# A change to a kernel

A Trainium2 kernel in raw Bass. Each change is traced through the code before it is run; then its result is given, and at the end why.

## The inputs

From the reference program:

~~~python
D_MODEL = 1024
BATCH = 1
SEQ = 256
DEPTH = 2
CHUNK = 64
Q_BLOCK = 128
PLE_DIM = 256
MLA_HEADS = 4
MLA_NOPE = 64
MLA_ROPE = 32
MLA_V = 64
MLA_Q_RANK = 192
MLA_KV_RANK = 128
ROPE_THETA = 10000.0
DIFF_HEADS = 4
DIFF_QK = 64
DIFF_V = 2 * DIFF_QK
SB_HEADS = 4
SB_D = 64
REL_BUCKETS = 32
REL_MAX_DIST = 128
N_EXPERTS = 16
N_GROUPS = 4
EXPERTS_PER_GROUP = N_EXPERTS // N_GROUPS
TOP_K = 2
D_EXPERT = 512
MLA_IN = MLA_Q_RANK + MLA_KV_RANK + MLA_ROPE
DIFF_IN = 2 * DIFF_HEADS * 2 * DIFF_QK + DIFF_HEADS * DIFF_V
SB_IN = 3 * SB_HEADS * SB_D
D_IN = MLA_IN + DIFF_IN + SB_IN
D_MIX = MLA_HEADS * MLA_V + DIFF_HEADS * DIFF_V + SB_HEADS * SB_D
DEEPNORM_ALPHA = (2 * DEPTH) ** 0.25
DEEPNORM_BETA = (8 * DEPTH) ** -0.25
EPS = 1e-5
NEG_INF = -1e30
N_META = 16
GRID_W = 64
BLOCK = 128
FRONT_PAD = BLOCK - N_META
EPS_2 = 1e-6
D_FF = 4 * D_MODEL
A_HEADS = 4
A_DK = 128
A_DV = 128
A_CHUNK = 64
A_CONV = 5
A_QKW = A_HEADS * A_DK
A_VW = A_HEADS * A_DV
B_HEADS = 8
B_KV = 2
def setup_inputs(seed=0):
    out = dict(first_inputs(seed))
    for name, value in second_inputs(seed + 1).items():
        if name != "x":
            out[name + "_2"] = value
    return out
def setup_inputs(seed=0):
    import zlib
    import numpy as np
    out = dict(_drawn_inputs(seed))
    spreads = {}
    factors = {'mla_q_norm': 8.0,
     'mla_kv_norm': 4.355,
     'attn_norm_g_2': 3.746,
     'a_out_norm_g_2': 6.909,
     'b_q_norm_g_2': 8.0,
     'b_k_norm_g_2': 8.0,
     'b_sink_2': 8.0,
     'c_q_norm_g_2': 8.0,
     'c_k_norm_g_2': 8.0}
    for name, (base, spread) in spreads.items():
        noise = np.random.default_rng([zlib.crc32(name.encode()), seed]).standard_normal(out[name].shape)
        drawn = base * np.exp(spread * noise) if base else spread * noise
        out[name] = __import__('jax').numpy.asarray(drawn.astype(out[name].dtype))
    for name, factor in factors.items():
        out[name] = (out[name] * factor).astype(out[name].dtype)
    return out
~~~

## The kernel

This version passes the check below. Parts that the changes do not touch are left out, as marked.

~~~python
import concourse.bass as bass
from concourse import mybir
from contextlib import ExitStack
import numpy as np
import math
F32 = mybir.dt.float32
F32R = mybir.dt.float32r
I32 = mybir.dt.int32
ALU = mybir.AluOpType
ACT = mybir.ActivationFunctionType
AX = mybir.AxisListType
P = 128
DM = 1024
KC = DM // P
S = 256
# ... lines 16 to 49 left out
N_META, GRID_W, LEVELS = 16, 64, 7
NT2 = NT + 1
LT = S + N_META
# ... lines 53 to 62 left out
CONV_IN = LT + A_CONV - 1
# ... lines 64 to 70 left out
def const_tables():
# ... lines 72 to 81 left out
    add("ident", np.eye(P))
# ... lines 83 to 89 left out
    add("t5_edge", np.array([e for _, e in edges], np.float32))
# ... lines 91 to 94 left out
    first = n
# ... lines 96 to 113 left out
    for name, fn in (("ax_cos", np.cos), ("ax_sin", np.sin)):
        a = np.zeros((NT2, P, axis), np.float32)
        a.reshape(NT2 * P, axis)[:LT] = fn(ang)
        add(name, a.transpose(1, 0, 2).reshape(P, NT2 * axis))
    return np.concatenate(parts, 1).astype(np.float32), at, first, cut
CONST, CAT, CONST1, CONST2 = const_tables()
EDGE_BUCKETS = [b for b, _ in sorted(T5_EDGES, key=lambda x: x[1])]
NSLOT = 6
SLOT_W = 4096
def program(nc, A, out):
    ctx = ExitStack()
    with ctx:
# ... lines 126 to 132 left out
        ps = ctx.enter_context(nc.psum_tensor("ps", [P, 8, 512], F32))
        ring, ring_r = sb_pair("ring", NSLOT * SLOT_W)
        consts = sb("consts", CONST1)
# ... lines 136 to 149 left out
        def C(name):
            a, n = CAT[name]
            if a < CONST1:
                return consts[:, a:a + n]
            return ln_par[:, a - CONST1:a - CONST1 + n] if a < CONST2 else bias_t[:, a - CONST2:a - CONST2 + n]
        ident = C("ident")
# ... lines 156 to 240 left out
        uT = hT_t[:, :].rearrange("p (k s) -> p k s", s=LT)
# ... lines 242 to 245 left out
        tzT = view(7920, A_H * LT, pat="p (c s) -> p c s", c=A_H)
        tqb = view(9456, NT2 * B_QW, pat="p (t n) -> p t n", t=NT2)
        tkvb = view(10992, NT2 * KVB, pat="p (t n) -> p t n", t=NT2)
        cacc = view(11808, 8 * LT, pat="p (c s) -> p c s", c=8)
# ... lines 250 to 272 left out
        qpT = work(0, 4 * LT, pat="p (h s) -> p h s", h=4)
        kpT = work(1088, LT)
        w_prob = [work(a, 4 * LT, pat="p (h w) -> p h w", h=4) for a in (1408, 2496, 6656)]
# ... lines 276 to 282 left out
        cKT = view(8960, C_KV * LT, pat="p (h s) -> p h s", h=C_KV)
        c_prob = [view(a, 4 * LT, pat="p (h w) -> p h w", h=4) for a in (9504, 10592, 3584)]
        c_pT = [v.rearrange("p (b h q) -> p b h q", b=3, h=4) for v in (view(11680, 3 * 512), y_t[:, 0:3 * 512])]
        rl = [view(i * 1088, 4 * LT, pat="p (f s) -> p f s", f=4) for i in range(2)]
        fh = [view(2176 + i * 1088, 4 * LT, pat="p (f s) -> p f s", f=4) for i in range(2)]
        fh_lo = [view(2176 + i * 1088, 4 * LT, of=arena_r, pat="p (f s) -> p f s", f=4) for i in range(2)]
        fh_hi = [view(8704 + i * 1088, 4 * LT, of=arena_r, pat="p (f s) -> p f s", f=4) for i in range(2)]
        uT_hi = view(6528, KC * LT, of=arena_r, pat="p (k s) -> p k s", k=KC)
        uT_lo = hT_r[:, :].rearrange("p (k s) -> p k s", s=LT)
# ... lines 292 to 300 left out
        accT = view(4352, KC * LT, pat="p (c s) -> p c s", c=KC)
# ... lines 302 to 379 left out
        pT_mm, pT_ev = sem("pT_mm"), sem("pT_ev")
# ... lines 381 to 426 left out
        FF_N = [LT, S]
        FF_CHUNKS = D_FF // 512
        FF_UNITS = [8 * FF_CHUNKS * L for L in range(DEPTH)]
        def ff_steps(eng, step):
            step(0, 0, first=True)
# ... lines 432 to 473 left out
        def _(sp):
            sp.dma_start(consts[:, :], A["consts"][:, 0:CONST1]).then_inc(const_load, 16)
# ... lines 476 to 481 left out
            for l in range(DEPTH):
# ... lines 483 to 510 left out
                def expert_loads(R, r, first):
                    with sp.Fori(first, MOE_TURNS) as i:
# ... lines 513 to 522 left out
                sp.wait_ge(crowd_ready, l + 1)
                crowded = sp.value_load(crowd[0:1, 0:1].bitcast(I32), min_val=0, max_val=1)
                with sp.If(crowded == 1):
                    with sp.Fori(1, ROUNDS) as r:
                        expert_loads(r + l * ROUNDS, r, 0)
                    sp.wait_ge(dn_mm, NE * ROUNDS * (l + 1))
                with sp.Else():
                    for n in range(NSLOT):
                        sp.wait_ge(slot_full[n], fullm(l, n) + 16 * (MOE_TURNS - 1))
                        sp.sem_inc(slot_full[n], 16 * MOE_TURNS * (ROUNDS - 1))
            def cols_of(name, c0, n):
                return A[name].rearrange("(k p) n -> p k n", p=P)[:, :, c0:c0 + n]
            ab_cols = [0, A_W, 2 * A_W, 3 * A_W, 4 * A_W + BA]
            for i, c0 in enumerate(ab_cols):
                wait_last_experts(DEPTH - 1, i)
                sp.dma_start(slot(i, KC), cols_of("w_in_ab", c0, 512)).then_inc(slot_full[i], 16)
            wait_last_experts(DEPTH - 1, 5)
            w5 = ring[:, 5 * SLOT_W:5 * SLOT_W + KC * KVB].rearrange("p (k n) -> p k n", n=KVB)
            sp.dma_start(w5[:, :, 0:BA], cols_of("w_in_ab", 4 * A_W, BA)).then_inc(slot_full[5], 16)
            sp.dma_start(w5[:, :, BA:KVB], cols_of("w_in_ab", 4 * A_W + BA + B_QW, 2 * B_KVW)).then_inc(slot_full[5], 16)
            for half in range(2):
                sp.wait_ge(ab_mm, AB_LAST[half])
                sp.dma_start(slot(half, KC), cols_of("w_out_ab", half * 512, 512)).then_inc(slot_full[half], 16)
            def ff_load(L, j, n, d):
                if n % 2 == 0:
                    src = A["w_ff1"][L].rearrange("(k p) n -> p k n", p=P)[:, :, bass.ds(j * 512, 512)]
                    sp.dma_start(slot(2 * d, KC), src).then_inc(slot_full[2 * d], 16)
                else:
                    src = A["w_ff2"][L].rearrange("(j k p) n -> j p k n", p=P, k=4)[bass.ds(j, 1)].rearrange("j p k n -> (j p) k n")
                    sp.dma_start(slot(2 * d + 1, 4), src).then_inc(slot_full[2 * d + 1], 16)
            for L in range(DEPTH):
                if L == 0:
                    sp.wait_ge(yT_mm, NT2)
                    ff_load(L, 0 + 1, 0, 1)
                    ff_load(L, 0 + 1, 1, 1)
                    for half in range(2):
                        sp.dma_start(slot(4 + half, KC), cols_of("w_qkv_c", half * 512, 512)).then_inc(slot_full[4 + half], 16)
                    sp.wait_ge(wo_mm, 3)
                    ff_load(L, 0, 0, 0)
                    sp.wait_ge(wo_mm, 6)
                    ff_load(L, 0, 1, 0)
                else:
                    sp.wait_ge(f2_mm, 8 * 8)
                    ff_load(L, 0, 1, 0)
                    ff_load(L, 1, 0, 1)
                    ff_load(L, 1, 1, 1)
                    for half in range(2):
                        sp.wait_ge(c_mm, 2 * NT - 1 + half)
                        sp.dma_start(slot(4 + half, KC), cols_of("w_out_c", half * 512, 512)).then_inc(slot_full[4 + half], 16)
                    sp.wait_ge(c_mm, NCG)
                    ff_load(L, 0, 0, 0)
                with sp.Fori(1, FF_TURNS) as i:
                    for d in range(2):
                        sp.wait_ge(f1_mm, i * 8 + (32 * L + 4 * d - 4))
                        ff_load(L, i * 2 + d, 0, d)
                        sp.wait_ge(f2_mm, i * 16 + (64 * L + 8 * d - 8))
                        ff_load(L, i * 2 + d, 1, d)
                if L == 0:
                    sp.wait_ge(f1_mm, 4 * 7)
                    sp.dma_start(slot(0, KC), cols_of("w_qkv_c", C_QW, 2 * C_KVW)).then_inc(slot_full[0], 16)
            for t in range(NT):
                sp.wait_ge(h_ready, 6 + 6 + 4 + 2 * (t + 1))
                sp.dma_start(out[t * P:(t + 1) * P, :], h[:, t, :]).then_inc(out_done, 16)
            sp.wait_ge(out_done, 16 * NT)
        @block.gpsimd
        def _(pool):
            pool.memset(eps2, EPS2)
            pool.memset(eps1, EPS)
            pool.memset(ones[:, :], 1.0).then_inc(setup_done, 1)
        @block.tensor
        def _(pe):
            def mm(o, lhsT, rhs, a, z):
                return pe.matmul(o, lhsT, rhs, start=a, stop=z)
            def turn_tile(src, t):
                for g in (2 * t, 2 * t + 1):
                    c0 = 4 * (g % 2)
                    for j in range(4):
                        ins = pe.transpose(ps[:, g, j * P:(j + 1) * P], src[:, t, (c0 + j) * P:(c0 + j + 1) * P], ident)
                    ins.then_inc(hT_mm, 1)
            def to_feature_major(src, n):
# ... lines 603 to 608 stand in the diff
            def normed_tile_in(n, t):
                pe.wait_ge(xT_act, NT * n + t + 1)
                if t == NT - 1:
                    pe.wait_ge(xT_dve, n + 1)
            pe.wait_ge(const_load, 16)
            pe.wait_ge(setup_done, 1)
            pe.wait_ge(h_load, 16)
            for l in range(DEPTH):
                if l > 0:
                    normed_tile(2 * l - 1, 0)
                    normed_tile_in(2 * l - 1, 0)
                else:
                    to_feature_major(h, 0)
                for i, (s, j, t, n) in enumerate(U_GROUPS):
                    if l > 0 and i == 1:
                        normed_tile(2 * l - 1, 1)
                        normed_tile_in(2 * l - 1, 1)
                    if i == 0 or U_GROUPS[i - 1][0] != s:
                        pe.wait_ge(slot_full[s], full(l, s))
                    if i >= 4:
                        pe.wait_ge(u_ev, NU * l + i - 3)
                    b = 4 + i % 4
                    w = ring[:, s * SLOT_W:s * SLOT_W + KC * W_COLS[s][1]].rearrange("p (k n) -> p k n", k=KC)
                    for k in range(KC):
                        if j is None:
                            ins = mm(ps[:, b, 0:n], hT[:, k, t * P:(t + 1) * P], w[:, k, 0:n], k == 0, k == KC - 1)
                        else:
                            ins = mm(ps[:, b, 0:S], w[:, k, j * P:(j + 1) * P], hT[:, k, :], k == 0, k == KC - 1)
                    ins.then_inc(u_mm, 1)
                pe.wait_ge(mla_norm, l + 1)
                for t in range(NT):
                    pe.transpose(ps[:, 0, t * P:(t + 1) * P], cqn[:, t, 0:P], ident)
                    pe.transpose(ps[0:MLA_QR - P, 1, t * P:(t + 1) * P], cqn[:, t, P:MLA_QR], ident)
                    ins = pe.transpose(ps[:, 2, t * P:(t + 1) * P], ckn[:, t, :], ident)
                ins.then_inc(cT_mm, 1)
                pe.wait_ge(cT_ev, 3 * (l + 1))
                pe.wait_ge(mla_load, 48 * (l + 1))
                o = KC * MLA_IN
                for t in range(NT):
                    mm(ps[:, t, 0:384], cqT[:, 0, t * P:(t + 1) * P], ring[:, o:o + 384], True, False)
                    mm(ps[:, t, 0:384], cqT[0:MLA_QR - P, 1, t * P:(t + 1) * P], ring[0:MLA_QR - P, o + 384:o + 768], False, True).then_inc(mq_mm, 1)
                for t in range(NT):
                    mm(ps[:, 2 + t, :], ckT[:, t * P:(t + 1) * P], ring[:, o + 768:o + 1280], True, True).then_inc(mq_mm, 1)
                pe.wait_ge(u_ev, NU * (l + 1))
                pe.wait_ge(mla_q, l + 1)
                for t in range(NT):
                    for hd in range(MLA_H):
                        ins = pe.transpose(ps[0:MLA_QK, 4 + t, hd * P:(hd + 1) * P], qr[:, t, hd, :], ident)
                    ins.then_inc(qkT_mm, 1)
                pe.wait_ge(mla_kv, l + 1)
                for t in range(NT):
                    for hd in range(MLA_H):
                        ins = pe.transpose(ps[0:MLA_QK, 6 + t, hd * P:(hd + 1) * P], kr[:, t, hd, :], ident)
                    ins.then_inc(qkT_mm, 1)
                pe.wait_ge(qkT_ev, 4 * (l + 1))
                def probs_times_v(n, t, src, v, dvw, out_bank):
                    for b in range(t + 1):
                        for hd in range(4):
                            ins = pe.transpose(ps[:, 6 + b, hd * P:(hd + 1) * P], src[:, hd, b * P:(b + 1) * P], ident)
                    ins.then_inc(pT_mm, 1)
                    pe.wait_ge(pT_ev, n + 1)
                    for hd in range(4):
                        for b in range(t + 1):
                            ins = mm(ps[:, out_bank, hd * dvw:(hd + 1) * dvw], pT[:, b, hd, :], v(b, hd), b == 0, b == t)
                    ins.then_inc(o_mm, 1)
                for t in range(NT):
                    w = P * (t + 1)
                    for hd in range(MLA_H):
                        b, c = (0, hd * P) if t == 0 else (1 + hd // 2, (hd % 2) * S)
                        ins = mm(ps[:, b, c:c + w], qT[0:MLA_QK, hd, t * P:(t + 1) * P], kT[0:MLA_QK, hd, 0:w], True, True)
                    ins.then_inc(s_mm, 1)
                for t in range(NT):
                    pe.wait_ge(s_exp, 4 * l + t + 1)
                    probs_times_v(4 * l + t, t, prob[0][t], lambda b, hd: mv[:, b, hd, :], MLA_V, 4 + t)
                pe.wait_ge(s_ready, 4 * l + 2)
                for t in range(NT):
                    w = P * (t + 1)
                    if t == 1:
                        pe.wait_ge(s_ready, 4 * l + 3)
                    for hd in range(DIFF_H):
# ... lines 689 to 738 left out
                for c in range(2):
                    for t in range(NT):
                        ins = pe.transpose(ps[:, 5, c * S + t * P:c * S + (t + 1) * P], p_tok[:, t, c * P:(c + 1) * P], ident)
                ins.then_inc(ppT_mm, 1)
                def turn_scores():
                    pe.wait_ge(rt_ev, l + 1)
                    for t in range(NT):
                        ins = pe.transpose(ps[:, 6, t * NE:(t + 1) * NE], scores_T[:, t * P:(t + 1) * P], ident[0:NE, 0:NE])
# ... lines 747 to 803 left out
                def turn(R, r, i, more):
                    def both(bank, x, n, j, chunks):
                        for k in range(chunks):
                            for d in range(2):
                                e = slice(d * CAP, (d + 1) * CAP)
                                ins = mm(ps[e, bank, :], x[:, k, e], n(3 * d + j)[:, k, :], k == 0, k == chunks - 1)
                        return ins
                    def weights_in(i, j):
                        for n in (j, 3 + j):
                            pe.wait_ge(slot_full[n], i * 16 + r * (16 * MOE_TURNS) + fullm(l, n))
                    pe.wait_ge(xg0_ev, i + R * (PAIRS + 1) + 1)
                    pe.wait_ge(xg1_ev, i + R * (PAIRS + 1) + 1)
                    weights_in(i, 0)
                    both(6, xT, lambda n: slot(n, KC), 0, KC).then_inc(gu_mm, 1)
                    pe.wait_ge(gt_ev, i + R * (PAIRS + 1) + 1)
                    weights_in(i, 1)
                    both(7, xT, lambda n: slot(n, KC), 1, KC).then_inc(gu_mm, 1)
                    pe.wait_ge(got0_ev, i + R * (PAIRS + 1) + 1)
                    for t in range(NT):
                        ins = pe.transpose(ps[:, 4, t * P:(t + 1) * P], pick[:, t, :], ident)
                    ins.then_inc(tr_mm, 1)
                    pe.wait_ge(got1_ev, i + R * (PAIRS + 1) + 1)
                    scatter()
                    pe.wait_ge(hid_ev, i + R * PAIRS + 1)
                    for f in range(FC):
                        ins = pe.transpose(ps[:, 6, f * P:(f + 1) * P], hid[:, f * P:(f + 1) * P], ident)
                    ins.then_inc(ht_mm, 1)
                    if more:
                        pe.wait_ge(sel_ready, i + R * (PAIRS + 1) + 2)
                        slot_gates(i * 2 + 2)
                        gather(0)
                    pe.wait_ge(tr_ev, i + R * PAIRS + 1)
                    if more:
                        gather(4)
                    pe.wait_ge(ht_ev, i + R * PAIRS + 1)
                    weights_in(i, 2)
                    for half in (1, 0):
                        if more:
                            pe.wait_ge((xg1_ev, xg0_ev)[half], i + R * (PAIRS + 1) + 2)
                        both(4 + half, hidT, lambda n: slot(n, FC)[:, :, half * 512:half * 512 + 512], 2, FC).then_inc(dn_mm, 1)
                def end(R, more):
                    pe.wait_ge(got0_ev, R * (PAIRS + 1) + (PAIRS + 1))
                    pe.wait_ge(got1_ev, R * (PAIRS + 1) + (PAIRS + 1))
                    if more:
                        scatter().then_inc(round_done, 1)
                        pe.wait_ge(gt_ev, R * (PAIRS + 1) + (PAIRS + 1))
                    else:
                        for t in range(NT):
                            for half in range(2):
                                mm(ps[:, 2 * t + half, :], pickT[:, t, :], got[:, half * 512:half * 512 + 512], False, True).then_inc(sum_done, 1)
                        pe.wait_ge(gt_ev, R * (PAIRS + 1) + PAIRS)
                def close():
                    for g in range(4):
                        mm(ps[:, g, :], zeros[:, 0:P], zeros[:, 0:512], False, True).then_inc(sum_done, 1)
                rounds(pe, l, begin, turn, end, ((xg_mm, 2 * PAIRS + 2, 2), (gt_mm, PAIRS + 1, 1), (tr_mm, PAIRS, 0), (gu_mm, NE, 0),
                                                 (ht_mm, PAIRS, 0), (dn_mm, NE, 0), (round_done, 1, 1)), close)
            def normed_T(n, hn):
                for t in range(NT2):
                    pe.wait_ge(un_ready, NT2 * n + t + 1)
                    for c in range(KC):
                        b, o = (2 * t + c // 4, (c % 4) * P) if t < NT else (4, c * N_META)
                        ins = pe.transpose(ps[:, b, o:o + rows(t)], un[0:rows(t), t, c * P:(c + 1) * P], ident[0:rows(t), 0:rows(t)])
                        if t == NT and c == KC - 1 or t < NT and c % 4 == 3:
                            ins.then_inc(uT_mm, 1)
                pe.wait_ge(uT_ev, 5 * (n + 1))
            def project_out(tiles, full_of, slots):
                for half in range(2):
                    pe.wait_ge(slot_full[slots[half]], full_of[half])
                    for t in range(tiles):
                        for k in range(KC):
                            ins = mm(ps[0:rows(t), 3 * half + t, :], uT[:, k, cols(t)], slot(slots[half], KC)[:, k, :], k == 0, k == KC - 1)
                        ins.then_inc(wo_mm, 1)
            def attend(which, q, k, v, probs, pTs, kvw, tile_rows):
                steps, base = ATT[which], ATT_BASE[which]
                def score(i):
                    t, g = steps[i]
                    if i > 0:
                        pe.wait_ge(s_ready, base + i)
                    for hd in range(GRP):
                        ins = mm(ps[0:tile_rows(t), hd, 0:LT], q(t, g, hd), k(g), True, True)
                    ins.then_inc(s_mm, 1)
                def turn(i):
                    t, _ = steps[i]
# ... lines 887 to 892 stand in the diff
                            ins = pe.transpose(ps[0:rows(b), 4 + b, hd * P:hd * P + r], probs[i % 3][0:r, hd, cols(b)], ident[0:r, 0:r])
                    ins.then_inc(pT_mm, 1)
                def weigh(i):
                    t, g = steps[i]
                    r = tile_rows(t)
                    pe.wait_ge(pT_ev, base + i + 1)
                    if i > 0:
                        pe.wait_ge(o_ev, base + i)
                    for b in range(NT2):
                        if kvw == P:
                            ins = mm(ps[:, 7, :], v(b, g), pTs[i % 2][0:rows(b), b, :, :], b == 0, b == NT2 - 1)
                            continue
                        for odd in range(2):
                            o = ps[kvw * odd:kvw * odd + kvw, 7, 0:2 * r].rearrange("p (c s) -> p c s", c=2)
                            ins = mm(o, v(b, g), pTs[i % 2][0:rows(b), b, odd::2, 0:r], b == 0, b == NT2 - 1)
                    ins.then_inc(o_mm, 1)
                score(0)
                for i in range(len(steps) + 2):
                    if i + 1 < len(steps):
                        score(i + 1)
                    if 0 < i <= len(steps):
                        turn(i - 1)
                    if i > 1:
                        weigh(i - 2)
            normed_T(0, 0)
            for i, (s, j, t, n) in enumerate(AB_GROUPS):
                if i == 0 or AB_GROUPS[i - 1][0] != s:
                    pe.wait_ge(slot_full[s], ab_full[s])
                if i >= 4:
                    pe.wait_ge(ab_ev, i - 3)
                b = 4 + i % 4
                w = ring[:, s * SLOT_W:s * SLOT_W + KC * (KVB if s == 5 else 512)].rearrange("p (k n) -> p k n", k=KC)
                for k in range(KC):
                    if j is None:
                        ins = mm(ps[0:rows(t), b, 0:n], uT[:, k, cols(t)], w[:, k, 0:n], k == 0, k == KC - 1)
                    else:
                        ins = mm(ps[:, b, 0:LT], w[:, k, j * P:(j + 1) * P], uT[:, k, :], k == 0, k == KC - 1)
                ins.then_inc(ab_mm, 1)
            for c in range(2 * A_H):
                pe.wait_ge(sq_ready, c + 1)
                if c >= 4:
                    pe.wait_ge(l2_root, c - 3)
                mm(ps[:, c % 4, 0:LT], ones[:, :], cacc[:, c, :], True, True).then_inc(l2_mm, 1)
            pe.wait_ge(ab_ev, NAB)
            pe.wait_ge(qn_ready, 1)
            pe.wait_ge(l2_root, 2 * A_H)
            for t in range(NT2):
                for hp in range(4):
                    ins = pe.transpose(ps[:, t, hp * P:hp * P + rows(t)], qp[0:rows(t), t, hp * P:(hp + 1) * P], ident[0:rows(t), 0:rows(t)])
                ins = pe.transpose(ps[:, 3, cols(t)], tkvb[0:rows(t), t, BA:BA + B_KVW], ident[0:rows(t), 0:rows(t)])
                ins.then_inc(qT2_mm, 1)
            pe.wait_ge(qT2_ev, 4)
            attend(0, lambda t, g, hd: qpT[64 * g:64 * g + 64, hd, cols(t)], lambda g: kpT[64 * g:64 * g + 64, :],
                   lambda b, g: tkvb[0:rows(b), b, BA + B_KVW + g * B_HD:BA + B_KVW + (g + 1) * B_HD], w_prob, w_pT, B_HD, rows)
            pe.wait_ge(l2_done, 2 * A_H)
            pe.wait_ge(pT_ev, ATT_BASE[1])
            pe.wait_ge(o_ev, ATT_BASE[1])
            for t in range(NT2):
                for part in range(2):
                    n = 2 * t + part
                    if n >= 4:
                        pe.wait_ge(tok_ev, n - 3)
                    for hd in range(A_H):
                        ins = pe.transpose(ps[:, 4 + n % 4, hd * P:(hd + 1) * P], qkvF[:, (1 + part) * A_H + hd, t * P:(t + 1) * P], ident)
                    ins.then_inc(tok_mm, 1)
            pe.wait_ge(decay_dve, 2)
            pe.wait_ge(s_ready, ATT_BASE[1])
            for t in range(NT2):
                for d in range(2):
                    mm(ps[:, 0, t * 8 + d * 4:t * 8 + d * 4 + 4], C("tri_le" if d == 0 else "tri_ge"), g3[:, t, d * 4:d * 4 + 4], True, True)
            mm(ps[:, 0, 24:48], ones[:, :], g_t, True, True).then_inc(gc_mm, 1)
            pe.wait_ge(decay_dve, 3)
            pe.wait_ge(tok_ev, 6)
            step = ti = 0
            for chunks, levels in INVERSE:
                units = group_units(chunks)
                for t in chunks:
                    tc = slice(t * P, (t + 1) * P)
                    if ti > 0:
                        pe.wait_ge(u_init, 2 * ti)
                        pe.wait_ge(t_ev, 2 * ti)
                        pe.wait_ge(ut_ready, step)
                    for hd in range(A_H):
                        mm(ps[:, 0, hd * P:(hd + 1) * P], qkvF[:, A_H + hd, tc], qkvF[:, A_H + hd, tc], True, True)
                    for hd in range(A_H):
                        ins = mm(ps[:, 1, hd * P:(hd + 1) * P], qkvF[:, A_H + hd, tc], qkvF[:, hd, tc], True, True)
                    ins.then_inc(kk_mm, 1)
                    own = [u for u in units if u[0] == t]
                    for _, d, u, _, _ in own:
# ... lines 982 to 987 stand in the diff
                            ins = pe.transpose(ps[:, 6 + d, hd * P:(hd + 1) * P], U_[t][d][:, hd, :], ident)
                        ins.then_inc(t_mm, 1)
                    ti += 1
                for lev in range(1, levels):
                    for i, (t, d, u, xb, wb) in enumerate(units):
                        n = step + i
                        pe.wait_ge(bt_ready, n + 1)
                        if lev == 1:
                            pe.wait_ge(t_ev, 2 * ti)
                        else:
                            pe.wait_ge(ut_ready, n - len(units) + 1)
                        for hd in range(A_H):
                            ins = mm(ps[:, xb, hd * P:(hd + 1) * P], BT[u][:, hd, :], T_[u][:, hd, :], True, True)
                        ins.then_inc(x_mm, 1)
                    for i, (t, d, u, xb, wb) in enumerate(units):
                        pe.wait_ge(x_ev, step + i + 1)
                        for hd in range(A_H):
                            ins = mm(ps[:, xb, hd * P:(hd + 1) * P], X_[u][:, hd, :], U_[t][d][:, hd, :], True, True)
                        if lev < levels - 1:
                            for hd in range(A_H):
                                ins = mm(ps[:, wb, hd * P:(hd + 1) * P], U_[t][d][:, hd, :], X_[u][:, hd, :], True, True)
                        ins.then_inc(vw_mm, 1)
                    step += len(units)
            pe.wait_ge(ut_ready, step)
            for i, (s, d, t) in enumerate(SCAN):
                tc = slice(t * P, (t + 1) * P)
                if s > 0:
                    pe.wait_ge(st_ready, i - 1)
                    for hd in range(A_H):
                        mm(ps[:, d, hd * P:(hd + 1) * P], qkvF[:, A_H + hd, tc], state[d][:, hd, :], True, True)
                    for hd in range(A_H):
                        ins = mm(ps[:, 2 + d, hd * P:(hd + 1) * P], qkvF[:, hd, tc], state[d][:, hd, :], True, True)
                    ins.then_inc(ks_mm, 1)
                pe.wait_ge(r_ready, i + 1)
                for hd in range(A_H):
                    ins = mm(ps[:, 4 + d, hd * P:(hd + 1) * P], U_[t][d][:, hd, :], resid[d][:, hd, :], True, True)
                ins.then_inc(vn_mm, 1)
                pe.wait_ge(vn_ev, i + 1)
                for hd in range(A_H):
                    ins = mm(ps[:, 6 + d, hd * P:(hd + 1) * P], QKT[t][d][:, hd, :], vnew[d][:, hd, :], True, True)
                if s < 2:
                    pe.wait_ge(kdec_ready, i + 1)
                    for hd in range(A_H):
                        ins = mm(ps[:, d, hd * P:(hd + 1) * P], kdec[d][:, hd, :], vnew[d][:, hd, :], True, True)
                ins.then_inc(os_mm, 1)
            pe.wait_ge(mix2_ready, 1)
            for t in range(NT2):
                for c in range(A_H):
                    ins = pe.transpose(ps[:, 2 * t, c * rows(t):(c + 1) * rows(t)], oacc[0:rows(t), t, c * P:(c + 1) * P], ident[0:rows(t), 0:rows(t)])
                ins.then_inc(yT_mm, 1)
            pe.wait_ge(yT_ev, NT2)
            project_out(NT2, wo_full, (0, 1))
            def feed_forward(L):
                n = FF_N[L]
                normed_T(2 * L + 1, L)
                def hidden(U, n, d, q, j):
                    pe.wait_ge(lo_ready, U + 1)
                    hi, lo = ff_hi[n % HI_BUFS], ff_unit(ring_r, d, q)
                    for e in range(2):
                        k = 2 * q + e
                        for f in range(4):
                            o, c = ps[:, f, 0:FF_N[L]], slice(f * P, (f + 1) * P)
                            mm(o, hi[:, e, c], uT_hi[:, k, 0:FF_N[L]], k == 0, False)
                            ins = mm(o, hi[:, e, c], uT_lo[:, k, 0:FF_N[L]], False, False)
                            if e == 1 and f == 3:
                                ins.then_inc(unit_used, 1)
                            ins = mm(o, lo[:, e, c], uT_hi[:, k, 0:FF_N[L]], False, k == KC - 1)
                            if k == KC - 1:
                                ins.then_inc(f1_mm, 1)
                def products(U, n, d, q):
                    pe.wait_ge(lo_ready, U + 1)
                    hi, lo = ff_hi[n % HI_BUFS], ff_unit(ring_r, d, q)
                    for e in range(2):
                        f = 2 * (q % 2) + e
                        for b in range(4):
                            o, c = ps[:, 4 + b, 0:FF_N[L]], slice(b * P, (b + 1) * P)
                            mm(o, hi[:, e, c], fh_hi[d][:, f, 0:FF_N[L]], f == 0, False)
                            ins = mm(o, hi[:, e, c], fh_lo[d][:, f, 0:FF_N[L]], False, False)
                            if e == 1 and b == 3:
                                ins.then_inc(unit_used, 1)
# ... lines 1068 to 1072 left out
                def step(j, d, first=False, last=False):
# ... lines 1074 to 1089 left out
                for t in range(FF_TILES[L]):
                    for c in range(KC):
                        ins = pe.transpose(ps[0:rows(t), 2 * t + c // 4, (c % 4) * P:(c % 4 + 1) * P], accT[:, c, cols(t)], ident)
# ... lines 1093 to 1108 left out
            for t in range(NT):
                for hd in range(C_H):
                    ins = pe.transpose(ps[:, 2 * t + hd // 4, (hd % 4) * P:(hd % 4 + 1) * P], cqr[:, t, hd * P:(hd + 1) * P], ident)
                    if hd % 4 == 3:
                        ins.then_inc(qT2_mm, 1)
            for t in range(NT2):
                for g in range(C_KV):
                    ins = pe.transpose(ps[:, 4 + g, cols(t)], ckr[0:rows(t), t, g * P:(g + 1) * P], ident[0:rows(t), 0:rows(t)])
# ... lines 1117 to 1124 left out
        def _(act):
# ... lines 1126 to 1294 left out
            act.dma_start(ln_par[:, 0:CONST2 - CONST1], A["consts"][:, CONST1:CONST2]).then_inc(const2_load, 16)
            act.dma_start(bias_t[:, 0:CONST.shape[1] - CONST2], A["consts"][:, CONST2:]).then_inc(const2_load, 16)
# ... lines 1297 to 1338 left out
            for i, (s, j, t, n) in enumerate(AB_GROUPS):
# ... lines 1340 to 1343 left out
                if s == 3:
                    ins = act.activation(tzT[:, j, :], ps[:, b, 0:LT], ACT.Copy)
                elif j is not None:
                    e = A_CONV // 2
                    copy(xc[:, 4 * s + j, e:e + N_META], ps[:, b, S:LT])
                    ins = copy(xc[:, 4 * s + j, e + N_META:e + LT], ps[:, b, 0:S])
# ... lines 1350 to 1354 left out
                if 0 <= c < NA:
                    act.wait_ge(conv_done, c + 1)
                    act.activation(qkvF[:, c, 0:S], cacc[:, c % 8, N_META:LT], ACT.Silu)
                    act.activation(qkvF[:, c, S:LT], cacc[:, c % 8, 0:N_META], ACT.Silu).then_inc(conv_act, 1)
# ... lines 1359 to 1361 left out
                if 0 <= c < 2 * A_H:
                    act.activation(cacc[:, c, :], qkvF[:, c, 0:LT], ACT.Square).then_inc(sq_ready, 1)
            for c in range(NAB - 2 - NA, 2 * A_H):
                act.activation(cacc[:, c, :], qkvF[:, c, 0:LT], ACT.Square).then_inc(sq_ready, 1)
            for c in range(2 * A_H):
                act.wait_ge(l2_mm, c + 1)
                act.activation(cacc[:, c, :], ps[:, c % 4, 0:LT], ACT.Sqrt, bias=eps2).then_inc(l2_root, 1)
# ... lines 1369 to 1371 left out
            copy(kpT, ps[:, 3, 0:LT]).then_inc(qT2_ev, 1)
# ... lines 1373 to 1392 left out
            for chunks, levels in INVERSE:
                units = group_units(chunks)
                for t in chunks:
                    own = [u for u in units if u[0] == t]
                    for _, d, u, _, _ in own:
                        act.wait_ge(dec_arg, 2 * ti + d + 1)
                        act.activation(T_[u], T_[u], ACT.Exp).then_inc(dec_exp, 1)
                    for _, d, u, _, _ in own:
# ... lines 1401 to 1403 left out
                for lev in range(1, levels):
                    for _, _, u, xb, _ in units:
# ... lines 1406 to 1414 left out
            def feed_forward(L):
# ... lines 1416 to 1437 left out
                def step(j, d, first=False, last=False):
# ... lines 1439 to 1457 left out
            for g in range(C_KV):
                copy(cKT[:, g, :], ps[:, 4 + g, 0:LT]).then_inc(qT2_ev, 1)
# ... lines 1460 to 1462 left out
        def _(dve):
# ... lines 1464 to 1476 left out
            def newton(o, x, a):
                link(ts(o.bitcast(I32), x.bitcast(I32), 1, None, ALU.logical_shift_right))
                link(ts(o.bitcast(I32), o.bitcast(I32), -1.0, float(0x5F3759DF), ALU.mult, ALU.add))
                for _ in range(3):
# ... lines 1481 to 1509 left out
            a, _ = CAT["t5_edge"]
            def above(e):
                ts(ge[e % 4], rel, consts[:, a + e:a + e + 1], None, ALU.is_ge).then_inc(edge_step, 1)
# ... lines 1513 to 1516 left out
            def edges(first, end):
                for e in range(first, end):
# ... lines 1519 to 1528 left out
            for l in range(DEPTH):
# ... lines 1530 to 1736 left out
                def select(col, r):
                    a, _ = CAT["iota"]
                    iota = consts[:, bass.ds(r * CAP + a, CAP)]
# ... lines 1740 to 1815 left out
            def add_tiles(tiles, wait, bank):
                for half in range(2):
                    for t in range(tiles):
# ... lines 1819 to 1821 left out
                        tt(h[0:r, t, c], h[0:r, t, c], ps[0:r, bank(half, t), :], ALU.add).then_inc(h_ready, 1)
            def attend(which, probs, tile_rows, between=None):
                steps, base = ATT[which], ATT_BASE[which]
                def masked(i):
# ... lines 1826 to 1831 left out
                    if which == 0:
                        for hd in range(GRP):
                            slope = 2.0 ** (-8.0 * (4 * g + hd + 1) / B_H)
                            ins = stt(probs[i % 3][0:r, hd, :], C(f"neg_dist{t}")[0:r, :], slope, ps[0:r, hd, 0:LT], ALU.mult, ALU.add)
# ... lines 1836 to 1839 left out
                    else:
                        link(dve.tensor_copy(probs[i % 3][0:r, :, :], ps[0:r, 0:4, 0:LT]))
# ... lines 1842 to 1886 left out
            dve.memset(qkvF[:, :, LT:TOKP], 0.0)
# ... lines 1888 to 1891 left out
            for c in range(NA):
# ... lines 1893 to 1896 left out
                link(ts(a, xc[:, c, 0:LT], conv_w[:, c, 0:1], None, ALU.mult))
                for j in range(1, A_CONV):
                    ins = stt(a, xc[:, c, j:j + LT], conv_w[:, c, j:j + 1], a, ALU.mult, ALU.add)
# ... lines 1900 to 1915 left out
            def delta_inputs(i):
# ... lines 1917 to 1925 left out
                for c in range(2 * i, min(2 * i + 2, 2 * A_H)):
                    dve.wait_ge(l2_root, c + 1)
                    link(dve.reciprocal(cacc[:, c, :], cacc[:, c, :]))
                    stt(qkvF[:, c, 0:LT], qkvF[:, c, 0:LT], A_D ** -0.5 if c < A_H else 1.0, cacc[:, c, :], ALU.mult, ALU.mult).then_inc(l2_done, 1)
# ... lines 1930 to 1945 left out
            eye = ident.unsqueeze(1).to_broadcast(shape4)
            def level_mask(lev, d):
                return C(f"level{lev}_{'fwd' if d == 0 else 'bwd'}").unsqueeze(1).to_broadcast(shape4)
            dve.wait_ge(tok_ev, 6)
            ti = 0
            for chunks, levels in INVERSE:
                units = group_units(chunks)
                for t in chunks:
                    own = [(d, u, slice(t * 8 + d * 4, t * 8 + d * 4 + 4)) for tt_, d, u, _, _ in units if tt_ == t]
# ... lines 1955 to 2031 left out
            def feed_forward(L):
# ... lines 2033 to 2056 left out
                def step(j, d, first=False, last=False):
                    for U, n, dd, q, ahead in ff_units(L, j, d, last):
# ... lines 2059 to 2061 left out
                        if n == 1 and not first:
# ... lines 2063 to 2113 left out
def kernel(**inputs):
# ... lines 2115 to 2117 left out
    arrays = {"consts": CONST}
# ... lines 2119 to 2141 left out
~~~

## The check

Each version is built for the chip and then run in the instruction-level simulator with its race detector on. The run must end, and the outputs must be finite and agree with the reference within bounds. A version can fail by a data race, a semaphore race, a deadlock, NaN or inf, wrong values, a read of memory that it has not written, or a refusal by the build. The simulator fills memory that was never written with NaN and refuses most reads of bytes that still belong to an earlier tile. The race detector takes semaphore waits and drains, with what follows from them, as order. Queue order serves between TensorE's matmuls and transposes, except in the row-tile case below; on another engine it does not order a compute instruction's write after an earlier compute instruction's read, whatever the distance. It also counts as data races, when nothing orders them, two engines on one PSUM bank and 32-partition quadrant, reads included; two matmuls from different row tiles of one tiling mode into one bank and quadrant; and two Pool instructions in which different Q7 cores both read or both write the same 16 partitions, the cores being counted from each operand's start partition. A wait on an engine's compute instruction covers its earlier compute instructions. Most reads of SBUF or PSUM bytes last written under another tensor's name are refused, padding included.

## Change 1, to the kernel above

~~~diff
--- before.py
+++ after.py
@@ -603,6 +603,9 @@
                 for t in range(NT):
                     turn_tile(src, t)
                 pe.wait_ge(hT_ev, 4 * (n + 1))
+            def stay_busy(bank, count, first=0):
+                for _ in range(count):
+                    mm(ps[:, bank, first:], ident, consts[:, 0:512 - first], True, True)
             def normed_tile(n, t):
                 pe.wait_ge(xhat_ready, NT * n + t + 1)
                 turn_tile(h, t)
@@ -887,6 +890,7 @@
                     r = tile_rows(t)
                     if i > 0:
                         pe.wait_ge(pT_ev, base + i)
+                    stay_busy(0, 4, LT)
                     pe.wait_ge(p_ready, P_BASE[which] + i + 1)
                     for b in range(NT2):
                         for hd in range(GRP):
@@ -982,6 +986,7 @@
                         pe.wait_ge(row_in, 2 * ti + d + 1)
                         mm(ps[:, 2 + d, :], ones[:, :], BT[u].rearrange("p h d -> p (h d)"), True, True)
                         mm(ps[:, 4 + d, :], ones[:, :], X_[u].rearrange("p h d -> p (h d)"), True, True).then_inc(row_mm, 1)
+                    stay_busy(6, 8)
                     for _, d, u, _, _ in own:
                         pe.wait_ge(u_init, 2 * ti + d + 1)
                         for hd in range(A_H):
~~~

### Trace

1. The hunks.
 - Hunk 1 adds `stay_busy(bank, count, first=0)`: `count` closed matmuls into `ps[:, bank, first:]`, with stationary `ident` and moving `consts[:, 0:512 - first]`. There is no semaphore.
 - Hunk 2 calls `stay_busy(0, 4, LT)` in `attend.turn`, after the `pT_ev` wait and before the `p_ready` wait. It touches bank 0, columns 272 to 511, four times.
 - Hunk 3 calls `stay_busy(6, 8)` in the inverse, after the `row_mm` matmuls and before the `u_init` waits. It touches all of bank 6, eight times.

2. Hunk 1, operands. LT = 256 + 16 = 272. With `first`=272 the output has 240 columns and the moving operand is `consts[:, 0:240]`; with 0 both have 512. One bank is 512 fp32, so each output fits. `ident` is 128x128, so all 128 partitions are written. Are the bytes of `consts` there? `sp.dma_start(consts[:, :], A["consts"][:, 0:CONST1])` fills that tensor, and PE executes `pe.wait_ge(const_load, 16)` first. CONST1 itself is in left-out lines, but t5_edge, iota and other tables are read from `consts` beside the 128-column ident. Nothing printed shows a width below 512. The operands are legal for the engine: SBUF in, PSUM out. Nothing reads the products, so their values do not matter by themselves.

3. Hunk 3, bank 6. Who last used it? Before the loop, the token transposes go to `ps[:, 4 + n % 4, ...]`, so n=2 lands in bank 6, and `pe.wait_ge(tok_ev, 6)` covers all six evacuations. At ti=0 that closes it. At ti=1, the earlier chunk's transposes into `ps[:, 6 + d, ...]` with d=0 are bank 6, and `pe.wait_ge(t_ev, 2 * ti)` asks for 2, both evacuations. If the previous group's levels used bank 6 as `xb` or `wb`, `pe.wait_ge(ut_ready, step)` stands ahead; the bank numbers in `group_units` are left out. The row matmuls use banks 2 to 5, so their readers are elsewhere. The following transposes into bank 6 are TensorE after TensorE, and matmuls complete in program order. No fault is visible here.

4. Hunk 2, order on PE. The driver is: `score(0)`; then for each i, `score(i + 1)`, `turn(i - 1)`, `weigh(i - 2)`. First trips with base 0:
 - i=0: `score(1)` waits `s_ready` 1 and writes banks 0 to 3, columns 0:272; then `s_mm` rises.
 - i=1: `score(2)` waits `s_ready` 2, writes banks 0 to 3 and raises `s_mm`. Then `turn(0)` has no `pT_ev` wait and issues four matmuls into bank 0. Only afterwards comes `p_ready`.
 - i=2: `score(3)` waits `s_ready` 3, then `turn(1)` waits `pT_ev` 1 and writes bank 0 again.

5. Who reads bank 0 then? In `masked(i)` VectorE has `stt(probs[i % 3][0:r, hd, :], ..., ps[0:r, hd, 0:LT], ...)`; hd=0 is bank 0. For which=1 it is `dve.tensor_copy(probs[i % 3][0:r, :, :], ps[0:r, 0:4, 0:LT])`, again including bank 0. These reads release the scores through `s_ready`, as the wait in `score` shows.

6. Is the read of scores 2 finished before the matmuls of `turn(0)`? That would need `s_ready` 3. PE has waited only for 2, which covers scores 0 and 1. `s_ready` 3 is first waited in `score(3)`, at the next trip. So PE does not wait for this read.

7. Could VectorE instead be held until after the filler? It would need a PE increment later than the filler, such as `pT_mm` of turn 0. The printed reuse of `probs[i % 3]` asks step 2 for no earlier turn, and step 3 only for turn 0. At a middle trip, i=3: step 4 reuses the buffer of step 1, while the filler belongs to turn 2. The wait lines 1826 to 1831 are left out, so a stricter wait cannot be excluded, but three buffers need none.

8. Do disjoint columns help? Reads use 0:272 and writes 272:512. The Trainium skill's PSUM page says that two engines in one bank and 32-partition quadrant at once collide even at disjoint columns, and the check counts this as a race. The filler covers all four quadrants, so it meets every row range `0:r`.

9. The last trips. With n steps, i=n-1 issues no score but runs `turn(n-2)`, whose filler follows `score(n-1)`; `s_ready` for that score is again not waited. At i=n, `turn(n-1)` also places filler before its `p_ready` wait. The exposure recurs throughout both attentions.

10. Would values or progress fail first? Score groups are all closed with start and stop True, so cleared bits do not spoil an accumulation, and the filler leaves columns 0:272 alone. No semaphore count changes, so no deadlock follows.

11. Weighing: hunk 3 closes by `tok_ev`, `t_ev` and `ut_ready`. Hunk 2 puts TensorE writes in bank 0 beside VectorE's reads of the scores just issued, with no printed order between them. The forecast is a data race by PSUM bank conflict, at the first `turn` of the first attention.

Verdict before the run: it fails with a data race (chance of passing: 8 in 100).

### Result

The version failed with a data race.

~~~text
PsumBankConflict: PSUM bank conflict (core 0): PE WRITE(ps) and the earlier DVE READ(ps) both use PSUM bank 0, partitions 0-31, and nothing orders them: the earlier instruction is DVE instruction #1016 and engine PE is only synchronized with DVE instructions through #1011.
Prior Instruction I-9265 : DVE TensorScalarPtr wait:S[pT_mm]>=12 out=[dt.float32@ring_set+14848:[[24576, 16], [1, 272]]] in=[dt.float32@bias_set+544:[[1536, 16], [1, 272]], 0.03125, dt.float32@ps_set:[[4096, 16], [1, 272]]] op0=AluOpType.mult reverse0=False op1=AluOpType.add reverse1=False apply_transpose=False is_tensor_scalar_addr=False is_scalar_tensor_tensor=True is_tensor_tensor_scan=False negate_second_output=False 
Current Instruction I-2896 :  PE Matmult wait:S[pT_ev]>=12 out=[dt.float32@ps_set+272:[[4096, 128], [1, 240]]] in=[dt.float32@consts_set:[[1486, 128], [1, 240]], dt.float32@consts_set:[[1486, 128], [1, 128]]] start_tensor_calc=True stop_tensor_calc=True tile_size=(128, 128) tile_position=(0, 0) 
~~~

## Trying a fix

Step 9 found it: Matmult I-2896 (bank 0, from column 272, `pT_ev` 12) is unordered against DVE #1016, a 16-row score read; PE is synchronized only through #1011. The filler needs a bank whose readers are awaited: bank 4, emptied before the preceding `pT_ev` wait passes.

~~~diff
--- before.py
+++ after.py
@@ -891,5 +891,5 @@
                     if i > 0:
                         pe.wait_ge(pT_ev, base + i)
-                    stay_busy(0, 4, LT)
+                    stay_busy(4, 4, LT)
                     pe.wait_ge(p_ready, P_BASE[which] + i + 1)
                     for b in range(NT2):
~~~

At later turns `pT_ev` covers the earlier reads of bank 4. At the first turn `ab_ev` covers them in the first attention; in the second the wait for the `cKT` copies likely does, in left-out lines. The transposes into bank 4 follow on the same engine, and no count or memory total changes. The main risk is a left-out reader of bank 4; hunk 3 in bank 6 still looks ordered by `tok_ev`, `t_ev` and `ut_ready`. Chance of passing: 90 in 100.

The patched version passed the check.

The run confirms that four filler matmuls into bank 4, columns 272 to 511, stay ordered in every turn of both attentions; the patched version was not run on a chip. The patch cures the fault and gives up nothing of the change: no wait is added. The try guessed at left-out lines for the `cKT` wait, and said so. `stay_busy(6, 8)` passed beside it.

## Why change 1 failed

The rule, from the check and the Trainium skill's PSUM page, is one engine at a time per bank and 32-partition quadrant; columns 272 to 511 do not escape it. Before the change, PE wrote bank 0 in `attend` only in `score`, from `score(1)` on behind its own `s_ready` wait.

The slope 0.03125 is 2^-5, so 4g + hd + 1 = 5: group 1, head 0, hence bank 0. The 16 rows are the meta tile, so this is likely the last of six steps, step 5; ATT and ATT_BASE are left out. A base of 8 fits: the filler's `pT_ev` 12 is then `turn(4)`, and VectorE's `pT_mm` 12 covers `turn(0)` to `turn(3)`. So the filler of `turn(3)` precedes that read. At trip 5 `if i + 1 < len(steps)` is false, no `score` brings a new `s_ready` wait, and the filler of `turn(4)` is free to meet it.

On a chip an overlap raises `PSUM_COLLISION` and spoils reads even at disjoint columns, so harm is possible there; not run.

The trace in hindsight. The forecast was right. Steps 5 and 8 hold and bear on it, and step 9's first case, "issues no score but runs `turn(n-2)`", is likely the reported pair.

Step 11 likely misplaces it: "at the first `turn` of the first attention". With the likely base of 8, `pT_ev` 12 marks `turn(4)`, the fifth.

Step 7 left stricter waits open, since lines 1826 to 1831 are left out. The result points to one: with that base, buffer reuse would ask step 5 for `pT_mm` 11, but the read waits for 12. If every step waits likewise, the filler of `turn(0)` precedes step 2's read, so step 6's example is ordered after all and step 9's "recurs throughout both attentions" is likely too wide. The patched version keeps `stay_busy(6, 8)` and passes, which settles step 3's doubt under this check.

To carry over. When filler matmuls are added to a PSUM bank that another engine reads or writes in the same 32-partition quadrants, check order in both directions on every trip, especially the closing ones, where a skipped issue also skips its wait; unused columns of the bank give no protection.
